# A change to a kernel

A Trainium2 kernel in Tile for eight cores. Each change is traced through the code before it is run; then its result is given, and at the end why.

## The inputs

From the reference program:

~~~python
D_MODEL = 1024
BATCH = 1
SEQ = 1024
DEPTH = 1
N_META = 16
BLOCK_Q = 128
EPS = 1e-6
NEG_INF = -1e30
SSM_WIDTH = D_MODEL // 2
SSM_GROUP = 16
SSM_GROUPS = SSM_WIDTH // SSM_GROUP
SSM_STATE = 64
DT_MIN = 1e-3
DT_MAX = 1e-1
ATT_HEADS = 4
QK_DIM = 64
V_DIM = 2 * QK_DIM
ATT_WIDTH = ATT_HEADS * V_DIM
QK_COLS = ATT_HEADS * 2 * QK_DIM
IN_COLS = SSM_WIDTH + 2 * QK_COLS + ATT_WIDTH + 2 * D_MODEL
SPLITS = (SSM_WIDTH,
          SSM_WIDTH + QK_COLS,
          SSM_WIDTH + 2 * QK_COLS,
          SSM_WIDTH + 2 * QK_COLS + ATT_WIDTH,
          SSM_WIDTH + 2 * QK_COLS + ATT_WIDTH + D_MODEL)
D_FF = ((8 * D_MODEL // 3 + 127) // 128) * 128
CONV_W = 3
kernel_name = 'hybrid_s5_diffattn_convffn_block'
~~~

## The kernel

This version passes the check below. Parts that the changes do not touch are left out, as marked.

~~~python
import math
from contextlib import ExitStack
import concourse.bass as bass
from concourse import mybir
BF = mybir.dt.bfloat16
F32 = mybir.dt.float32
HF = mybir.dt.float16
AF = mybir.ActivationFunctionType
ALU = mybir.AluOpType
AX = mybir.AxisListType
ALL = ("core_a", "core_b", "hbm")
GROUPS = [list(range(8))]
EPS = 1e-6
MAGIC = 12582912.0
TWO_PI = 6.2831845
def input_shard_spec():
    return {
        "ssm_a_re": (None, ALL, None),
        "ssm_a_im": (None, ALL, None),
        "ssm_log_dt": (None, ALL),
        "ssm_b_re": (None, ALL, None, None),
        "ssm_b_im": (None, ALL, None, None),
        "ssm_c_re": (None, ALL, None, None),
        "ssm_c_im": (None, ALL, None, None),
        "ssm_d": (None, ALL, None),
    }
def bc(ap, axis, n):
    a = ap.unsqueeze(axis)
    shape = list(a.shape)
    shape[axis] = n
    return a.broadcast_to(shape)
def kernel(tc, ins, outs):
    nc = tc.nc
    ET = mybir.EngineType
# ... lines 35 to 37 left out
    V, S, G, T = nc.vector, nc.scalar, nc.gpsimd, nc.tensor
    sy = nc.sync
    ds = bass.ds
    SET_EXP = "natural_log_exp_and_others"
    SET_GELU = "gelu_apprx_tanh_and_others"
# ... lines 43 to 46 left out
    const = st.enter_context(tc.tile_pool(name="const", bufs=1))
    wp = st.enter_context(tc.tile_pool(name="wp", bufs=1))
    early = ExitStack()
    e1 = early.enter_context(tc.tile_pool(name="early1", bufs=1))
    mid = ExitStack()
    ep = mid.enter_context(tc.tile_pool(name="mid", bufs=1, side="right"))
    ek = mid.enter_context(tc.tile_pool(name="midk", bufs=2, side="right"))
    ident = const.tile([128, 128], BF, name="ident")
    identh = const.tile([128, 128], HF, name="identh")
    ones_bf = const.tile([128, 128], BF, name="ones_bf")
    pA = const.tile([128, 8], F32, name="pA")
    pB = const.tile([128, 8], F32, name="pB")
    pD = const.tile([128, 10], F32, name="pD")
    pC = const.tile([128, 101], F32, name="pC")
    pf = const.tile([128, 1], F32, name="pf")
    epst = const.tile([128, 1], F32, name="epst")
    sub02 = const.tile([128, 1], F32, name="sub02")
    gqk = const.tile([68, 1], F32, name="gqk")
    nlam = const.tile([128, 1], F32, name="nlam")
    xown_m = const.tile([64, 2, 1024], BF, name="xown_m")
    xown_h = const.tile([2, 1024], BF, name="xown_h")
    hown = const.tile([128, 8, 2, 65], HF, name="hown")
    sigs = const.tile([128, 8, 130], HF, name="sigs")
    siga = const.tile([128, 8, 130], HF, name="siga")
    ysend = const.tile([128, 8, 2, 65], BF, name="ysend")
    yrecv = const.tile([128, 8, 2, 65], BF, name="yrecv")
    asend8 = const.tile([128, 8, 65], BF, name="asend8")
    arecv = const.tile([128, 8, 65], BF, name="arecv")
    KB = 1024
    rec = wp.tile([128, 8, 1024], HF, name="rec", offset=20 * KB)
    w_glu = wp.tile([128, 4, 512], BF, name="w_glu", offset=0)
    w_so = wp.tile([128, 4, 1024], BF, name="w_so", offset=4 * KB)
    w_ao = wp.tile([128, 4, 1024], BF, name="w_ao", offset=12 * KB)
    w_o = wp.tile([128, 8, 1024], BF, name="w_o", offset=20 * KB)
    hal_d = nc.dram_tensor("halo_rows", [8, 2, 1024], BF)
    wst = e1.tile([128, 8, 384], BF, name="wst")
    wqkvh = e1.tile([128, 8, 448], HF, name="wqkvh")
    xb = e1.tile([128, 1024], BF, name="xb")
    xm = e1.tile([16, 1024], BF, name="xm")
    hsend = e1.tile([128, 8, 128], HF, name="hsend")
    sqj = e1.tile([128, 1024], BF, name="sqj")
    xns = [e1.tile([128, 1024], HF, name="xn%d" % i) for i in range(2)]
    qk_ext = e1.tile([128, 9, 4, 68], HF, name="qk_ext")
    hnT = e1.tile([128, 8, 1040], HF, name="hnT")
    wu = e1.tile([128, 8, 64], BF, name="wu")
    w_g = e1.tile([128, 8, 2048], BF, name="w_g")
    Wt = e1.tile([128, 4, 28, 16], BF, name="Wt")
    TB = e1.tile([128, 4, 2, 8, 16], BF, name="TB")
    pa = e1.tile([128, 28, 16], F32, name="pa")
    pb = e1.tile([128, 28, 16], F32, name="pb")
    pag = [e1.tile([128, 8, 16], F32, name="pag%d" % i) for i in range(2)]
    scr = e1.tile([128, 520], F32, name="scr")
    nvec = e1.tile([128, 130], F32, name="nvec")
    prA = ep.tile([8, 128], BF, name="prA")
    prB = ep.tile([8, 128], BF, name="prB")
    prD = ep.tile([10, 128], BF, name="prD")
    prC = ep.tile([101, 128], BF, name="prC")
    ldt = ep.tile([128, 4], BF, name="ldt")
    bre = ep.tile([128, 4, 16], BF, name="bre")
    bim = ep.tile([128, 4, 16], BF, name="bim")
    crow = ep.tile([64, 2, 2, 64], BF, name="crow")
    S.dma_start(out=prA[:], in_=ins["norm1_g"][0].rearrange("(m p) -> m p", p=128))
    pid = nc.partition_id()
    par = pid % 2
# ... lines 111 to 115 left out
    G.affine_select(out=ident[:], in_=ident[:], compare_op=ALU.not_equal, fill=1.0, base=0,
                    pattern=[[-1, 128]], channel_multiplier=1)
# ... lines 118 to 121 left out
    EX = ep.tile([128, 44], F32, name="EX")
    sg = ep.tile([128, 44], F32, name="sg")
    posA = ep.tile([128, 9], F32, name="posA")
    nn = ep.tile([128, 1], F32, name="nn")
# ... lines 126 to 133 left out
    dif = ep.tile([128, 128], F32, name="dif")
    iota(dif[:], pattern=[[-1, 128]], base=0, channel_multiplier=1)
    IJ = ep.tile([128, 2, 128], BF, name="IJ")
# ... lines 137 to 166 left out
    for a in range(2):
        sy.dma_start(out=xown_m[:, a, :], in_=xs[a, ds(pid * 64, 64)])
    sy.dma_start(out=hal_d[0, :, :], in_=meta[14:16, :])
    sy.dma_start(out=hal_d[1:8, :, :], in_=x[0:896, :].rearrange("(r t) d -> r t d", t=128)[:, 126:128, :])
    wup = ins["w_up"][0].rearrange("(k p) (z n) -> p k z n", p=128, z=2)
    V.memset(epst[:], EPS)
    V.memset(ones_bf[:], 1.0)
    V.tensor_copy(identh[:], ident[:])
    c01 = ep.tile([128, 2], F32, name="c01")
    V.memset(c01[:, 0:1], 0.0)
    V.memset(c01[:, 1:2], 1.0)
    V.tensor_copy(pf[:], c01[:, ds(par, 1)])
    opf = ep.tile([128, 1], F32, name="opf")
    V.tensor_scalar(opf[:], pf[:], -1.0, 1.0, op0=ALU.mult, op1=ALU.add)
    slp = ep.tile([128, 4], F32, name="slp")
    for h in range(4):
        V.memset(slp[:, h:h + 1], 2.0 ** (-2.0 * (h + 1)))
    sl = ep.tile([128, 1], F32, name="sl")
    V.tensor_copy(sl[:], slp[:, ds(head, 1)])
    posB = ep.tile([128, 9], F32, name="posB")
    ind = ep.tile([128, 1], F32, name="ind")
    tmp1 = ep.tile([128, 1], F32, name="tmp1")
    V.memset(posA[:, 8:9], 0.0)
    V.tensor_scalar(posB[:, 0:4], bc(nn[:, 0], 1, 4), pf[:], None, op0=ALU.add)
    V.tensor_scalar(posB[:, 4:8], bc(nn[:, 0], 1, 4), opf[:], None, op0=ALU.add)
    V.tensor_scalar(ind[:], nn[:], 15.0, None, op0=ALU.is_gt)
    V.tensor_scalar(tmp1[:], pf[:], -2.0, -15.0, op0=ALU.mult, op1=ALU.add)
    V.scalar_tensor_tensor(tmp1[:], in0=tmp1[:], scalar=ind[:], in1=nn[:], op0=ALU.mult, op1=ALU.add)
    V.tensor_scalar(posB[:, 8:9], tmp1[:], pf[:], -16.0, op0=ALU.add, op1=ALU.add)
    V.tensor_scalar(posA[:], posA[:], sl[:], None, op0=ALU.mult)
    V.tensor_scalar(posB[:], posB[:], sl[:], None, op0=ALU.mult)
    masks = ep.tile([128, 2, 128], BF, name="masks")
    V.tensor_scalar(masks[:, 0, :], dif[:], 0.0, -1e30, op0=ALU.is_lt, op1=ALU.mult)
    V.tensor_scalar(dif[:], dif[:], opf[:], 0.0, op0=ALU.subtract, op1=ALU.is_lt)
    V.tensor_scalar(masks[:, 1, :], dif[:], -1e30, None, op0=ALU.mult)
    E_sw = ep.tile([128, 128], BF, name="E_sw")
    V.memset(sg[:], 1.0)
    V.memset(sg[:, 0:36:2], -1.0)
    V.memset(sg[:, 36:44], 0.0)
    V.scalar_tensor_tensor(EX[:], in0=sg[:], scalar=pf[:], in1=EX[:], op0=ALU.mult, op1=ALU.add)
    dmask = ep.tile([128, 28], F32, name="dmask")
    V.tensor_scalar(dmask[:], EX[:, 0:28], 0.0, None, op0=ALU.is_ge)
    V.tensor_scalar(EX[:], EX[:], 0.0, None, op0=ALU.max)
    ph0 = ep.tile([128, 1], F32, name="ph0")
    V.memset(ph0[0:64, :], 0.25)
    V.memset(ph0[64:128, :], 0.0)
    sgn = ep.tile([128, 1], F32, name="sgn")
    V.memset(sgn[0:64, :], 1.0)
    V.memset(sgn[64:128, :], -1.0)
    ps1 = ExitStack()
    pp = ps1.enter_context(tc.psum_pool(name="pp1", bufs=2))
    def ptile(pool, shape, dt, tag, bufs=None):
        return pool.tile(shape, dt, name=tag, tag=tag, **({"bufs": bufs} if bufs else {}))
    tpa = ptile(pp, [128, 8], BF, "w")
    T.transpose(tpa[:], prA[:], ident[0:8, 0:8])
    V.tensor_copy(pA[:], tpa[:])
    n1g = pA[:]
    n2g = pC[:, 88:96]
    glub = pC[:, 96:100]
    are = pB[:, 0:4]
    aim = pB[:, 4:8]
    dcol = pD[:, 0:4]
    kT = ep.tile([68, 2, 1040], HF, name="kT")
    qT = ep.tile([68, 2, 520], HF, name="qT")
    vt = ep.tile([128, 9, 192], BF, name="vt")
    hmeta = ep.tile([128, 8, 16], HF, name="hmeta")
    NP = lambda b: 16 if b == 8 else 128
    col0 = lambda b: (b // 4) * 520 + 8 + 128 * (b % 4)
    state = {}
    def norm(src, P, i):
        ss = ek.tile([128, 1], F32, name="ss")
        rr = ek.tile([128, 1], F32, name="rr")
        S.activation(sqj[:P, :], src[:P, :], AF.Square, accum_out=ss[:P, :])
        S.activation(rr[:P, :], ss[:P, :], AF.Ln, scale=1.0 / 1024, bias=epst[:P, :])
        S.activation(rr[:P, :], rr[:P, :], AF.Exp, scale=-0.5)
        xn = xns[i]
        V.tensor_scalar(xn[:P, :], src[:P, :], rr[:P, :], None, op0=ALU.mult)
        tp = ptile(pp, [128, 8, 128], HF, "tp", 1)
        for k in range(8):
            T.transpose(tp[:, k, :P], xn[:P, 128 * k:128 * k + 128], identh[:P, :P])
        return tp
    def fetch(b):
        R = (par if b < 4 else opar) * 4 + b % 4
        src = rec[:, ds(R, 1), :].rearrange("p a (k t) -> p (a k) t", k=8)
        return V.tensor_copy(hnT[:, :, col0(b):col0(b) + 128], src)
    def project(b):
        P = NP(b)
        own = b < 4 or b == 8
        f0, n0 = (0, 0) if own else (128, 2)
        qps = ptile(pp, [128, 448], F32, "mm", 3)
        for k in range(8):
            l = hmeta[:, k, :] if b == 8 else hnT[:, k, col0(b):col0(b) + 128]
            T.matmul(qps[:P, f0:448], lhsT=l, rhs=wqkvh[:, k, f0:448], start=(k == 0), stop=(k == 7))
        state[b] = (P, n0, own, qps)
    def qk_norm(b):
        P, n0, own, qps = state[b]
        qv = qps[:, 0:256].rearrange("p (a d) -> p a d", a=4)
        sq2 = ek.tile([128, 4, 64], F32, name="sq2", bufs=1)
        s4 = ek.tile([128, 4], F32, name="s4")
        S.activation(sq2[:P, n0:4], qv[:P, n0:4], AF.Square)
        V.tensor_reduce(s4[:P, n0:4], sq2[:P, n0:4], axis=AX.X, op=ALU.add)
        S.copy(vt[:P, b, :], qps[:P, 256:448])
        S.activation(s4[:P, n0:4], s4[:P, n0:4], AF.Ln, scale=1.0 / 64, bias=epst[:P, :])
        S.activation(s4[:P, n0:4], s4[:P, n0:4], AF.Exp, scale=-0.5)
        V.tensor_tensor(qk_ext[:P, b, n0:4, 0:64], qv[:P, n0:4], bc(s4[:P, n0:4], 2, 64), op=ALU.mult)
        tq = ptile(pp, [68, 4, 128], HF, "tq")
        for z in range(n0, 4):
            T.transpose(tq[:, z, :P], qk_ext[:P, b, z, :], identh[:P, :P])
        state[b] = tq
    def qk_out(b):
        tq = state[b]
        if b == 8:
            V.tensor_scalar(qT[:, :, 0:8], tq[:, 0:2, 0:8], gqk[:], None, op0=ALU.mult)
            V.tensor_copy(kT[:].rearrange("p j (o s) -> p j o s", o=2)[:, :, :, 0:8],
                          tq[:, 2:4, 0:16].rearrange("p j (o s) -> p j o s", o=2))
        else:
            c0 = col0(b)
            if b < 4:
                V.tensor_scalar(qT[:, :, c0:c0 + 128], tq[:, 0:2, :], gqk[:], None, op0=ALU.mult)
            V.tensor_copy(kT[:, :, c0:c0 + 128], tq[:, 2:4, :])
    ORDER = (8, 0, 4, 1, 5, 2, 6, 3, 7)
    tp = norm(xb, 128, 0)
    V.tensor_copy(hsend[:], tp[:])
    with tc.collective(replica_groups=GROUPS, shared_outs=[rec[:]], sems=1, stream="hn") as cc:
# ... lines 291 to 294 left out
    G.memset(qk_ext[:, :, 0:2, 64:66], 1.0)
    G.memset(qk_ext[:, :, 2:4, 66:68], 1.0)
    for j in range(2):
        G.tensor_scalar(qk_ext[:, :, j, 66], posA[:], -1.0, None, op0=ALU.mult)
        G.tensor_scalar(qk_ext[:, :, j, 67], posB[:], -1.0, None, op0=ALU.mult)
        G.tensor_copy(qk_ext[:, :, 2 + j, 64], posA[:])
        G.tensor_copy(qk_ext[:, :, 2 + j, 65], posB[:])
    Sel = ep.tile([128, 4, 224], BF, name="Sel")
    G.memset(Sel[:], 0.0)
    for m in range(4):
        G.tensor_copy(Sel[:, m, 96:128], ident[:, m:128:4])
    V.tensor_copy(E_sw[:], IJ[:, ds(par, 1), :].squeeze(1))
    def outer2(dst, e0, a0, e1_, a1, n, sub, e, A, B):
        e.tensor_tensor(A[:, 0:n, :], bc(e0, 2, 16), bc(a0, 1, n), op=ALU.mult)
        e.tensor_tensor(B[:, 0:n, :], bc(e1_, 2, 16), bc(a1, 1, n), op=ALU.mult)
        e.tensor_tensor(dst, A[:, 0:n, :], B[:, 0:n, :], op=ALU.subtract if sub else ALU.add)
    tpb_ = ptile(pp, [128, 8], BF, "w")
    T.transpose(tpb_[:], prB[:], ident[0:8, 0:8])
    V.tensor_copy(pB[:], tpb_[:])
    dt_ = ep.tile([128, 4], F32, name="dt_")
    S.activation(dt_[:], ldt[:], AF.Exp)
    adt = ep.tile([128, 4], F32, name="adt")
    V.tensor_tensor(adt[:], are, dt_[:], op=ALU.mult)
    th = ep.tile([128, 4], F32, name="th")
    rnd = ep.tile([128, 4], F32, name="rnd")
    V.tensor_tensor(th[:], aim, dt_[:], op=ALU.mult)
    V.tensor_scalar(th[:], th[:], 1.0 / (2.0 * math.pi), None, op0=ALU.mult)
    def frac(ap, scratch, e=V):
        e.tensor_scalar(scratch, ap, MAGIC, MAGIC, op0=ALU.add, op1=ALU.subtract)
        e.tensor_tensor(ap, ap, scratch, op=ALU.subtract)
    frac(th[:], rnd[:])
    th8 = ep.tile([128, 4], F32, name="th8")
    V.tensor_scalar(th8[:], th[:], 8.0, None, op0=ALU.mult)
    frac(th8[:], rnd[:])
    mag = ep.tile([128, 4, 44], F32, name="mag")
    Pt = ep.tile([128, 4, 44], F32, name="Pt")
    Qt = ep.tile([128, 4, 44], F32, name="Qt")
    sc44 = scr[:, 0:176].rearrange("p (g e) -> p g e", g=4)
    for g in range(4):
        S.activation(mag[:, g, :], EX[:], AF.Exp, scale=adt[:, g:g + 1])
        V.tensor_scalar(Pt[:, g, :], EX[:], th[:, g:g + 1], ph0[:], op0=ALU.mult, op1=ALU.add)
    V.tensor_scalar(Qt[:], Pt[:], 0.25, None, op0=ALU.add)
    frac(Pt[:], sc44)
    frac(Qt[:], sc44)
    rot = ep.tile([128, 2, 4, 130], F32, name="rot", tag="rot")
    rotC, rotS = rot[:, 0], rot[:, 1]
    scr3 = scr[:].rearrange("p (g e) -> p g e", g=4)
    def fold(k):
        if k in (2, 5):
            S.activation(wqkvh[:, k, 0:384], wst[:, k, :], AF.Copy, scale=n1g[:, k:k + 1])
        else:
            V.tensor_scalar(wqkvh[:, k, 0:384], wst[:, k, :], n1g[:, k:k + 1], None, op0=ALU.mult)
    for g in range(4):
        V.tensor_scalar(rotS[:, g, :], nvec[:], th8[:, g:g + 1], None, op0=ALU.mult)
    fold(0)
    V.tensor_scalar(scr3, rotS, MAGIC, MAGIC, op0=ALU.add, op1=ALU.subtract)
    fold(1)
    fold(2)
    V.tensor_tensor(rotS, rotS, scr3, op=ALU.subtract)
    fold(3)
    V.tensor_scalar(rotC, rotS, 0.25, None, op0=ALU.add)
    fold(4)
    fold(5)
    V.tensor_scalar(scr3, rotC, MAGIC, MAGIC, op0=ALU.add, op1=ALU.subtract)
    fold(6)
    V.tensor_tensor(rotC, rotC, scr3, op=ALU.subtract)
    fold(7)
    V.tensor_tensor(wqkvh[:, :, 384:448], wu[:], bc(n1g, 2, 64), op=ALU.mult)
    tp = norm(xm, 16, 1)
    V.tensor_copy(hmeta[:], tp[:, :, 0:16])
    V.tensor_copy(hnT[:].rearrange("p k (o s) -> p k o s", o=2)[:, :, :, 0:8],
                  tp[:, :, 0:16].rearrange("p k (o s) -> p k o s", o=2))
    for t in (Pt, Qt, rotS, rotC):
        S.activation(t[:], t[:], AF.Sin, scale=TWO_PI)
    S.preload_act_table_set(SET_EXP)
    tpd_ = ptile(pp, [128, 10], BF, "w")
    T.transpose(tpd_[:], prD[:], ident[0:10, 0:10])
    V.tensor_copy(pD[:], tpd_[:])
    V.memset(gqk[:], 1.0)
    V.tensor_tensor(gqk[0:64, :], pD[0:64, 4:5], pD[0:64, 5:6], op=ALU.mult)
    V.tensor_scalar(gqk[0:64, :], gqk[0:64, :], 0.125, None, op0=ALU.mult)
    c_r = ep.tile([128, 4, 16], F32, name="c_r")
    c_i = ep.tile([128, 4, 16], F32, name="c_i")
    for z, dst in ((0, c_r), (1, c_i)):
        tpc = ptile(pp, [128, 64], BF, "w")
        T.transpose(tpc[:], crow[:, z].rearrange("p a b -> p (a b)"), ident[0:64, 0:64])
        V.tensor_copy(dst[:].rearrange("p g c -> p (g c)"), tpc[:])
    NTAB = 6
    small = lambda n: ep.tile([128, 4], F32, name=n)
    lbr, lbi, den, f_r, f_i, t4 = [small(n) for n in ("lbr", "lbi", "den", "f_r", "f_i", "t4")]
    med = lambda n, dt=F32: ep.tile([128, 4, 16], dt, name=n)
    bbr, bbi, t64, crs, cis = [med(n) for n in ("bbr", "bbi", "t64", "crs", "cis")]
    CC = med("CC", BF)
    CT = ep.tile([128, 2, 4, 8, 16], BF, name="CT")
    Pm = ep.tile([128, 4, 28], F32, name="Pm")
    Qm = ep.tile([128, 4, 28], F32, name="Qm")
    todo = [
        lambda: V.tensor_tensor(Pt[:], Pt[:], mag[:], op=ALU.mult),
        lambda: V.tensor_tensor(Qt[:], Qt[:], mag[:], op=ALU.mult),
        lambda: V.tensor_scalar(lbr[0:64, :], Pt[0:64, :, 36], -1.0, None, op0=ALU.add),
        lambda: V.tensor_scalar(lbr[64:128, :], Qt[64:128, :, 36], -1.0, None, op0=ALU.add),
        lambda: V.tensor_scalar(lbi[0:64, :], Qt[0:64, :, 36], -1.0, None, op0=ALU.mult),
        lambda: V.tensor_copy(lbi[64:128, :], Pt[64:128, :, 36]),
        lambda: V.tensor_tensor(den[:], are, are, op=ALU.mult),
        lambda: V.tensor_tensor(t4[:], aim, aim, op=ALU.mult),
        lambda: V.tensor_tensor(den[:], den[:], t4[:], op=ALU.add),
        lambda: V.reciprocal(den[:], den[:]),
        lambda: V.tensor_tensor(f_r[:], lbr[:], are, op=ALU.mult),
        lambda: V.tensor_tensor(t4[:], lbi[:], aim, op=ALU.mult),
        lambda: V.tensor_tensor(f_r[:], f_r[:], t4[:], op=ALU.add),
        lambda: V.tensor_tensor(f_r[:], f_r[:], den[:], op=ALU.mult),
        lambda: V.tensor_tensor(f_i[:], lbi[:], are, op=ALU.mult),
        lambda: V.tensor_tensor(t4[:], lbr[:], aim, op=ALU.mult),
        lambda: V.tensor_tensor(f_i[:], f_i[:], t4[:], op=ALU.subtract),
        lambda: V.tensor_tensor(f_i[:], f_i[:], den[:], op=ALU.mult),
        lambda: V.tensor_tensor(bbr[:], bre[:], bc(f_r[:], 2, 16), op=ALU.mult),
        lambda: V.tensor_tensor(t64[:], bim[:], bc(f_i[:], 2, 16), op=ALU.mult),
        lambda: V.tensor_tensor(bbr[:], bbr[:], t64[:], op=ALU.subtract),
        lambda: V.tensor_tensor(bbi[:], bim[:], bc(f_r[:], 2, 16), op=ALU.mult),
        lambda: V.tensor_tensor(t64[:], bre[:], bc(f_i[:], 2, 16), op=ALU.mult),
        lambda: V.tensor_tensor(bbi[:], bbi[:], t64[:], op=ALU.add),
        lambda: V.tensor_scalar(crs[:], c_r[:], sgn[:], None, op0=ALU.mult),
        lambda: V.tensor_scalar(cis[:], c_i[:], sgn[:], None, op0=ALU.mult),
        lambda: V.tensor_copy(CC[0:64], c_r[0:64]),
        lambda: V.tensor_scalar(CC[64:128], c_i[64:128], -1.0, None, op0=ALU.mult),
        lambda: V.tensor_tensor(Pm[:], Pt[:, :, 0:28], bc(dmask[:], 1, 4), op=ALU.mult),
        lambda: V.tensor_tensor(Qm[:], Qt[:, :, 0:28], bc(dmask[:], 1, 4), op=ALU.mult),
    ]
    project(8)
    first = fetch(0)
    project(0)
    for i, b in enumerate(ORDER):
        if i + 2 < 9:
            fetch(ORDER[i + 2])
            project(ORDER[i + 2])
        qk_norm(b)
        if i:
            qk_out(ORDER[i - 1])
        for _ in range(NTAB):
            if todo:
                todo.pop(0)()
        if i == 4:
            for g in range(4):
                PB, QB = Pt[:, g, 28:36], Qt[:, g, 28:36]
                outer2(TB[:, g, 0], PB, bbr[:, g], QB, bbi[:, g], 8, False, G, *pag)
                outer2(TB[:, g, 1], PB, bbi[:, g], QB, bbr[:, g], 8, True, G, *pag)
            for g in range(4):
                PC, QC = Pt[:, g, 36:44], Qt[:, g, 36:44]
                outer2(CT[:, 0, g], PC, crs[:, g], QC, cis[:, g], 8, False, G, *pag)
                outer2(CT[:, 1, g], QC, crs[:, g], PC, cis[:, g], 8, True, G, *pag)
    qk_out(ORDER[8])
    lamp = ep.tile([64, 2], F32, name="lamp")
    V.tensor_tensor(lamp[:], pD[0:64, 6:10:2], pD[0:64, 7:10:2], op=ALU.mult)
    ones_f = ep.tile([64, 128], F32, name="ones_f")
    V.memset(ones_f[:], 1.0)
    lps = ptile(pp, [128, 2], F32, "w")
    T.matmul(lps[:], lhsT=ones_f[:], rhs=lamp[:], start=True, stop=True)
    lame = ep.tile([128, 2], F32, name="lame")
    S.activation(lame[:], lps[:], AF.Exp)
    V.tensor_tensor(nlam[:], lame[:, 1:2], lame[:, 0:1], op=ALU.subtract)
    V.tensor_scalar(nlam[:], nlam[:], -(0.8 - 0.6), None, op0=ALU.add)
    tpc_ = ptile(pp, [128, 102], BF, "w")
    T.transpose(tpc_[:, 0:101], prC[:], ident[0:101, 0:101])
    V.tensor_copy(pC[:], tpc_[:, 0:101])
    V.tensor_scalar(sub02[:], pC[:, 100:101], 1.0 - (0.8 - 0.6), None, op0=ALU.mult)
    for t in range(4):
        d = sy.dma_start(out=w_g[:, :, 512 * t:512 * t + 512], in_=wk[:, :, 2048 + 512 * t:2560 + 512 * t])
        if t == 0:
            tc.add_manual_dep(d.ins, first.ins.name,
# ... lines 464 to 473 left out
    ps2 = ExitStack()
    p2 = ps2.enter_context(tc.psum_pool(name="pp2", bufs=1, reuse_waits="tile"))
    w_ = lambda shape, dt: ptile(p2, shape, dt, "w", 3)
    kv = kT[:].rearrange("p j (o s) -> p j o s", o=2)
# ... lines 478 to 481 left out
    trip = [(0, 3), (3, 6), (6, 8)]
    def gate(z, t):
        a, b = trip[t]
        dst = (sigs, siga)[z]
        gp = ptile(p2, [128, 3, 130], F32, "g", 1)
        for m in range(a, b):
            for k in range(8):
                c0 = z * 1024 + m * 128
                T.matmul(gp[:, m - a, :], lhsT=w_g[:, k, c0:c0 + 128], rhs=hv[:, k, :], start=(k == 0), stop=(k == 7))
        S.copy(dst[:, a:b, :], gp[:, 0:b - a, :])
    U = ep.tile([128, 4, 130], BF, name="U")
    def ssm1():
        u_sb = ep.tile([128, 4, 8, 16], BF, name="u_sb", tag="uy")
        u_m = ep.tile([2, 4, 8, 16], BF, name="u_m")
# ... lines 496 to 513 left out
    BT = ep.tile([128, 4, 2, 128], BF, name="BT")
    Mt = ep.tile([128, 4, 128], BF, name="Mt")
    zt = ep.tile([128, 4, 130], F32, name="zt")
    zs = ep.tile([128, 4, 130], F32, name="zs", tag="zy")
    Rt = ep.tile([128, 4, 130], F32, name="Rt")
    V1 = ep.tile([128, 4, 131], BF, name="V1")
    V2 = ep.tile([128, 4, 131], BF, name="V2")
    def ssm2():
        tpb = w_([128, 8, 128], BF)
        for g in range(4):
# ... lines 524 to 553 left out
        V.tensor_tensor(V2[:, :, 1:131], Rt[:], rotS[:], op=ALU.mult)
    def a2a(recv_t, send_t, stream):
        with tc.collective(replica_groups=GROUPS, shared_outs=[recv_t], sems=1, stream=stream) as cc:
            (sem,) = cc.sems
            inc = cc.remote_dma_broadcast_einops(recv_t, send_t, remote_sem=sem, rearrange="R P S F -> S P R F")
            cc.wait_inc(sem, inc, acquire=[recv_t])
    def ssm3():
        ypad = ep.tile([65, 2, 8, 2, 64], BF, name="ypad", tag="rot")
        yg = ep.tile([65, 2, 8, 64], BF, name="yg", tag="uy")
        yTt = ep.tile([128, 2, 520], BF, name="yTt", tag="zy")
# ... lines 564 to 590 left out
    msS = ep.tile([128, 5, 2, 16], F32, name="msS")
    mxm = ep.tile([128, 5, 2], F32, name="mxm")
    def att_meta():
        msf = ptile(p2, [128, 5, 2, 16], F32, "g", 1)
        for i in range(-1, 4):
            M = 8 if i < 0 else 128
# ... lines 597 to 605 left out
    def att_scores(i):
        M = 8 if i < 0 else 128
        q0 = 0 if i < 0 else 8 + 128 * i
        nb = i + 1
        W = 128 * nb
        mx = ek.tile([128, 2], F32, name="mx") if nb else mxm[:, 0, :]
        ls = ek.tile([128, 2, 2], F32, name="ls")
        pm = ek.tile([128, 2, 16], BF, name="pm")
        msf = msS[:, i + 1]
        ptj = []
        for j in range(2):
            if nb:
# ... lines 618 to 625 left out
                pt = ek.tile([128, 2, 512], BF, name="pt%d" % j, bufs=2)
# ... lines 627 to 629 left out
        rl = ek.tile([128, 2], F32, name="rl")
# ... lines 631 to 636 left out
        dg = ek.tile([128, 2, 128], BF, name="dg")
# ... lines 638 to 640 left out
    def att_out(i):
        M = 8 if i < 0 else 128
# ... lines 643 to 645 left out
        wTm = ek.tile([16, 128], BF, name="wTm")
# ... lines 647 to 649 left out
        wT = ek.tile([128, 2, 4, 128], BF, name="wT")
# ... lines 651 to 667 left out
        osq = ek.tile([128, 128], F32, name="osq")
        oss = ek.tile([128, 1], F32, name="oss")
# ... lines 670 to 672 left out
        on = ek.tile([128, 128], BF, name="on")
# ... lines 674 to 711 left out
    lp = late.enter_context(tc.tile_pool(name="late", bufs=1, reuse_waits="tile"))
    lr = late.enter_context(tc.tile_pool(name="lateR", bufs=1, side="right", reuse_waits="tile"))
    ps4 = ExitStack()
    p4 = ps4.enter_context(tc.psum_pool(name="pp4", bufs=5, reuse_waits="tile"))
    p4d = ps4.enter_context(tc.psum_pool(name="pp4d", bufs=3, reuse_waits="tile"))
    w_up = []
    for c in range(11):
        t = lp.tile([128, 8, 2, 256], BF, name="w_up%d" % c, offset=8 * KB * c)
# ... lines 720 to 724 left out
    for c in range(2):
        t = lr.tile([128, 22, 512], BF, name="w_dn%d" % c)
# ... lines 727 to 729 left out
    h2T = lp.tile([128, 8, 130], BF, name="h2T", offset=B0)
    h2g = lp.tile([128, 8, 130], BF, name="h2g", offset=B0 + 2112)
    mix = lp.tile([128, 8, 130], BF, name="mix", offset=B0 + 4224)
    y512 = lp.tile([128, 4, 130], BF, name="y512", offset=B0 + 6336)
    y2 = lp.tile([128, 4, 130], BF, name="y2", offset=B0 + 7392)
    h2s = lp.tile([128, 8, 130], BF, name="h2s", offset=B0 + 8448)
    hf_ = lp.tile([128, 22, 128], BF, name="hf_", offset=B0 + 6336)
    r2 = lp.tile([128, 130], F32, name="r2", offset=B0 + 12000)
    hb = lp.tile([128, 4], F32, name="hb", offset=B0 + 12544)
    fin = lp.tile([128, 1024], BF, name="fin", offset=B0 + 12576)
    lk = lambda shape, dt, name, off, sz: [lp.tile(shape, dt, name="%s%d" % (name, i), offset=B0 + off + sz * i)
# ... lines 741 to 745 left out
    every = lp.tile([128, 8, 1024], BF, name="every", offset=0)
# ... lines 747 to 802 left out
    ups = {}
    def ffn_up(m):
        wt = w_up[m // 2]
        c0 = (m % 2) * 128
        ap_ = ptile(p4, [128, 2, 130], F32, "a")
        for z in range(2):
            for k in range(8):
                T.matmul(ap_[:, z, :], lhsT=wt[:, k, z, c0:c0 + 128], rhs=h2g[:, k, :], start=(k == 0), stop=(k == 7))
        cv = cv_[m % 3]
        S.activation(cv[:], ap_[:, 0, 2:130], AF.Identity, scale=cw(2, m), bias=pC[:, 66 + m:67 + m])
        V.scalar_tensor_tensor(cv[:], in0=ap_[:, 0, 1:129], scalar=cw(1, m), in1=cv[:], op0=ALU.mult, op1=ALU.add)
        V.scalar_tensor_tensor(cv[:], in0=ap_[:, 0, 0:128], scalar=cw(0, m), in1=cv[:], op0=ALU.mult, op1=ALU.add)
        ups[m] = (ap_, cv)
    def ffn_act(m):
        ap_, cv = ups[m]
        gl = gl_[m % 3]
        S.activation(gl[:], cv[:], AF.Gelu_apprx_tanh)
        V.tensor_tensor(hf_[:, m, :], gl[:], ap_[:, 1, 2:130], op=ALU.mult)
# ... lines 821 to 826 left out
    for c, (c0, n) in enumerate(((0, 512), (512, 256), (768, 256))):
# ... lines 828 to 847 left out
~~~

## The check

Each version is built for the chip and then run in the instruction-level simulator with its race detector on. The run must end, and the outputs must be finite and agree with the reference within bounds. A version can fail by a data race, a semaphore race, a deadlock, NaN or inf, wrong values, a read of memory that it has not written, or a refusal by the build. The simulator fills memory that was never written with NaN and refuses most reads of bytes that still belong to an earlier tile. Tile gives a tile its slot at its first write; tiles of one tag take their slots in the order in which the code first writes them, while other ready work may be reordered; a deadlock over slots is found when the kernel is built. The race detector takes semaphore waits and drains, with what follows from them, as order. Queue order serves between TensorE's matmuls and transposes, except in the row-tile case below; on another engine it does not order a compute instruction's write after an earlier compute instruction's read, whatever the distance. It also counts as data races, when nothing orders them, two engines on one PSUM bank and 32-partition quadrant, reads included; two matmuls from different row tiles of one tiling mode into one bank and quadrant; and two Pool instructions in which different Q7 cores both read or both write the same 16 partitions, the cores being counted from each operand's start partition. A wait on an engine's compute instruction covers its earlier compute instructions. Most reads of SBUF or PSUM bytes last written under another tensor's name are refused, padding included.

## Change 1, to the kernel above

~~~diff
--- before.py
+++ after.py
@@ -170,6 +170,8 @@
     sy.dma_start(out=hal_d[1:8, :, :], in_=x[0:896, :].rearrange("(r t) d -> r t d", t=128)[:, 126:128, :])
     wup = ins["w_up"][0].rearrange("(k p) (z n) -> p k z n", p=128, z=2)
     V.memset(epst[:], EPS)
+    hpi = ep.tile([128, 1], F32, name="hpi")
+    V.memset(hpi[:], TWO_PI / 4)
     V.memset(ones_bf[:], 1.0)
     V.tensor_copy(identh[:], ident[:])
     c01 = ep.tile([128, 2], F32, name="c01")
@@ -196,30 +198,21 @@
     V.tensor_scalar(posA[:], posA[:], sl[:], None, op0=ALU.mult)
     V.tensor_scalar(posB[:], posB[:], sl[:], None, op0=ALU.mult)
     masks = ep.tile([128, 2, 128], BF, name="masks")
-    V.tensor_scalar(masks[:, 0, :], dif[:], 0.0, -1e30, op0=ALU.is_lt, op1=ALU.mult)
-    V.tensor_scalar(dif[:], dif[:], opf[:], 0.0, op0=ALU.subtract, op1=ALU.is_lt)
-    V.tensor_scalar(masks[:, 1, :], dif[:], -1e30, None, op0=ALU.mult)
-    E_sw = ep.tile([128, 128], BF, name="E_sw")
+    dmask = ep.tile([128, 28], F32, name="dmask")
+    ph0 = ep.tile([128, 1], F32, name="ph0")
+    sgn = ep.tile([128, 1], F32, name="sgn")
     V.memset(sg[:], 1.0)
     V.memset(sg[:, 0:36:2], -1.0)
     V.memset(sg[:, 36:44], 0.0)
-    V.scalar_tensor_tensor(EX[:], in0=sg[:], scalar=pf[:], in1=EX[:], op0=ALU.mult, op1=ALU.add)
-    dmask = ep.tile([128, 28], F32, name="dmask")
-    V.tensor_scalar(dmask[:], EX[:, 0:28], 0.0, None, op0=ALU.is_ge)
-    V.tensor_scalar(EX[:], EX[:], 0.0, None, op0=ALU.max)
-    ph0 = ep.tile([128, 1], F32, name="ph0")
     V.memset(ph0[0:64, :], 0.25)
     V.memset(ph0[64:128, :], 0.0)
-    sgn = ep.tile([128, 1], F32, name="sgn")
     V.memset(sgn[0:64, :], 1.0)
     V.memset(sgn[64:128, :], -1.0)
+    E_sw = ep.tile([128, 128], BF, name="E_sw")
     ps1 = ExitStack()
     pp = ps1.enter_context(tc.psum_pool(name="pp1", bufs=2))
     def ptile(pool, shape, dt, tag, bufs=None):
         return pool.tile(shape, dt, name=tag, tag=tag, **({"bufs": bufs} if bufs else {}))
-    tpa = ptile(pp, [128, 8], BF, "w")
-    T.transpose(tpa[:], prA[:], ident[0:8, 0:8])
-    V.tensor_copy(pA[:], tpa[:])
     n1g = pA[:]
     n2g = pC[:, 88:96]
     glub = pC[:, 96:100]
@@ -253,45 +246,62 @@
         P = NP(b)
         own = b < 4 or b == 8
         f0, n0 = (0, 0) if own else (128, 2)
-        qps = ptile(pp, [128, 448], F32, "mm", 3)
+        qps = ptile(pp, [128, 448], F32, "mm", 4)
         for k in range(8):
             l = hmeta[:, k, :] if b == 8 else hnT[:, k, col0(b):col0(b) + 128]
             T.matmul(qps[:P, f0:448], lhsT=l, rhs=wqkvh[:, k, f0:448], start=(k == 0), stop=(k == 7))
         state[b] = (P, n0, own, qps)
-    def qk_norm(b):
-        P, n0, own, qps = state[b]
-        qv = qps[:, 0:256].rearrange("p (a d) -> p a d", a=4)
-        sq2 = ek.tile([128, 4, 64], F32, name="sq2", bufs=1)
-        s4 = ek.tile([128, 4], F32, name="s4")
-        S.activation(sq2[:P, n0:4], qv[:P, n0:4], AF.Square)
-        V.tensor_reduce(s4[:P, n0:4], sq2[:P, n0:4], axis=AX.X, op=ALU.add)
-        S.copy(vt[:P, b, :], qps[:P, 256:448])
-        S.activation(s4[:P, n0:4], s4[:P, n0:4], AF.Ln, scale=1.0 / 64, bias=epst[:P, :])
-        S.activation(s4[:P, n0:4], s4[:P, n0:4], AF.Exp, scale=-0.5)
-        V.tensor_tensor(qk_ext[:P, b, n0:4, 0:64], qv[:P, n0:4], bc(s4[:P, n0:4], 2, 64), op=ALU.mult)
-        tq = ptile(pp, [68, 4, 128], HF, "tq")
-        for z in range(n0, 4):
-            T.transpose(tq[:, z, :P], qk_ext[:P, b, z, :], identh[:P, :P])
-        state[b] = tq
-    def qk_out(b):
-        tq = state[b]
-        if b == 8:
+    def qk_norm(bs):
+        P = NP(bs[0])
+        nz = 4 if len(bs) == 1 else 6
+        sq2 = scr[:, 0:384].rearrange("p (a d) -> p a d", a=6)
+        s4 = ek.tile([128, 6], F32, name="s4")
+        spans = []
+        for b, o in zip(bs, (0, 4)):
+            _, n0, own, qps = state[b]
+            n = 4 - n0
+            qv = qps[:, 0:256].rearrange("p (a d) -> p a d", a=4)
+            spans.append((b, n0, o, n, qps, qv))
+            S.activation(sq2[:P, o:o + n], qv[:P, n0:4], AF.Square)
+        V.tensor_reduce(s4[:P, 0:nz], sq2[:P, 0:nz], axis=AX.X, op=ALU.add)
+        for b, n0, o, n, qps, qv in spans:
+            S.copy(vt[:P, b, :], qps[:P, 256:448])
+        S.activation(s4[:P, 0:nz], s4[:P, 0:nz], AF.Ln, scale=1.0 / 64, bias=epst[:P, :])
+        S.activation(s4[:P, 0:nz], s4[:P, 0:nz], AF.Exp, scale=-0.5)
+        for b, n0, o, n, qps, qv in spans:
+            V.tensor_tensor(qk_ext[:P, b, n0:4, 0:64], qv[:P, n0:4], bc(s4[:P, o:o + n], 2, 64), op=ALU.mult)
+        tq = ptile(pp, [68, 6, 128], HF, "tq", 2)
+        for b, n0, o, n, qps, qv in spans:
+            for z in range(n0, 4):
+                T.transpose(tq[:, o + z - n0, :P], qk_ext[:P, b, z, :], identh[:P, :P])
+        state[bs] = tq
+    kvo = kT[:].rearrange("p j (o s) -> p o j s", o=2)
+    def qk_out(bs):
+        tq = state[bs]
+        if len(bs) == 1:
             V.tensor_scalar(qT[:, :, 0:8], tq[:, 0:2, 0:8], gqk[:], None, op0=ALU.mult)
-            V.tensor_copy(kT[:].rearrange("p j (o s) -> p j o s", o=2)[:, :, :, 0:8],
-                          tq[:, 2:4, 0:16].rearrange("p j (o s) -> p j o s", o=2))
+            for o in range(2):
+                V.tensor_copy(kvo[:, o, :, 0:8], tq[:, 2:4, 8 * o:8 * o + 8])
         else:
-            c0 = col0(b)
-            if b < 4:
-                V.tensor_scalar(qT[:, :, c0:c0 + 128], tq[:, 0:2, :], gqk[:], None, op0=ALU.mult)
-            V.tensor_copy(kT[:, :, c0:c0 + 128], tq[:, 2:4, :])
-    ORDER = (8, 0, 4, 1, 5, 2, 6, 3, 7)
+            c0 = col0(bs[0])
+            V.tensor_scalar(qT[:, :, c0:c0 + 128], tq[:, 0:2, :], gqk[:], None, op0=ALU.mult)
+            V.tensor_copy(kvo[:, :, :, c0:c0 + 128], tq[:, 2:6, :].rearrange("p (o j) s -> p o j s", o=2))
     tp = norm(xb, 128, 0)
+    tpa = ptile(pp, [128, 8], BF, "w", 1)
+    T.transpose(tpa[:], prA[:], ident[0:8, 0:8])
+    V.scalar_tensor_tensor(EX[:], in0=sg[:], scalar=pf[:], in1=EX[:], op0=ALU.mult, op1=ALU.add)
+    V.tensor_scalar(masks[:, 0, :], dif[:], 0.0, -1e30, op0=ALU.is_lt, op1=ALU.mult)
+    V.tensor_scalar(dmask[:], EX[:, 0:28], 0.0, None, op0=ALU.is_ge)
+    V.tensor_scalar(dif[:], dif[:], opf[:], 0.0, op0=ALU.subtract, op1=ALU.is_lt)
+    V.tensor_scalar(EX[:], EX[:], 0.0, None, op0=ALU.max)
     V.tensor_copy(hsend[:], tp[:])
     with tc.collective(replica_groups=GROUPS, shared_outs=[rec[:]], sems=1, stream="hn") as cc:
         (sem,) = cc.sems
         inc = cc.remote_dma_broadcast_einops(rec[:], hsend[:].rearrange("p k t -> p (k t)"), remote_sem=sem,
                                              repeat="R p f -> S p R f")
         cc.wait_inc(sem, inc, acquire=[rec[:]])
+    V.tensor_copy(pA[:], tpa[:])
+    G.tensor_tensor(wqkvh[:, :, 384:448], wu[:], bc(n1g, 2, 64), op=ALU.mult)
     G.memset(qk_ext[:, :, 0:2, 64:66], 1.0)
     G.memset(qk_ext[:, :, 2:4, 66:68], 1.0)
     for j in range(2):
@@ -303,39 +313,23 @@
     G.memset(Sel[:], 0.0)
     for m in range(4):
         G.tensor_copy(Sel[:, m, 96:128], ident[:, m:128:4])
-    V.tensor_copy(E_sw[:], IJ[:, ds(par, 1), :].squeeze(1))
+    G.tensor_copy(E_sw[:], IJ[:, ds(par, 1), :].squeeze(1))
     def outer2(dst, e0, a0, e1_, a1, n, sub, e, A, B):
         e.tensor_tensor(A[:, 0:n, :], bc(e0, 2, 16), bc(a0, 1, n), op=ALU.mult)
         e.tensor_tensor(B[:, 0:n, :], bc(e1_, 2, 16), bc(a1, 1, n), op=ALU.mult)
         e.tensor_tensor(dst, A[:, 0:n, :], B[:, 0:n, :], op=ALU.subtract if sub else ALU.add)
-    tpb_ = ptile(pp, [128, 8], BF, "w")
+    tpb_ = ptile(pp, [128, 8], BF, "w", 1)
     T.transpose(tpb_[:], prB[:], ident[0:8, 0:8])
     V.tensor_copy(pB[:], tpb_[:])
     dt_ = ep.tile([128, 4], F32, name="dt_")
-    S.activation(dt_[:], ldt[:], AF.Exp)
     adt = ep.tile([128, 4], F32, name="adt")
-    V.tensor_tensor(adt[:], are, dt_[:], op=ALU.mult)
     th = ep.tile([128, 4], F32, name="th")
     rnd = ep.tile([128, 4], F32, name="rnd")
-    V.tensor_tensor(th[:], aim, dt_[:], op=ALU.mult)
-    V.tensor_scalar(th[:], th[:], 1.0 / (2.0 * math.pi), None, op0=ALU.mult)
-    def frac(ap, scratch, e=V):
-        e.tensor_scalar(scratch, ap, MAGIC, MAGIC, op0=ALU.add, op1=ALU.subtract)
-        e.tensor_tensor(ap, ap, scratch, op=ALU.subtract)
-    frac(th[:], rnd[:])
     th8 = ep.tile([128, 4], F32, name="th8")
-    V.tensor_scalar(th8[:], th[:], 8.0, None, op0=ALU.mult)
-    frac(th8[:], rnd[:])
     mag = ep.tile([128, 4, 44], F32, name="mag")
     Pt = ep.tile([128, 4, 44], F32, name="Pt")
     Qt = ep.tile([128, 4, 44], F32, name="Qt")
     sc44 = scr[:, 0:176].rearrange("p (g e) -> p g e", g=4)
-    for g in range(4):
-        S.activation(mag[:, g, :], EX[:], AF.Exp, scale=adt[:, g:g + 1])
-        V.tensor_scalar(Pt[:, g, :], EX[:], th[:, g:g + 1], ph0[:], op0=ALU.mult, op1=ALU.add)
-    V.tensor_scalar(Qt[:], Pt[:], 0.25, None, op0=ALU.add)
-    frac(Pt[:], sc44)
-    frac(Qt[:], sc44)
     rot = ep.tile([128, 2, 4, 130], F32, name="rot", tag="rot")
     rotC, rotS = rot[:, 0], rot[:, 1]
     scr3 = scr[:].rearrange("p (g e) -> p g e", g=4)
@@ -344,30 +338,51 @@
             S.activation(wqkvh[:, k, 0:384], wst[:, k, :], AF.Copy, scale=n1g[:, k:k + 1])
         else:
             V.tensor_scalar(wqkvh[:, k, 0:384], wst[:, k, :], n1g[:, k:k + 1], None, op0=ALU.mult)
+    S.activation(dt_[:], ldt[:], AF.Exp)
+    V.tensor_tensor(adt[:], are, dt_[:], op=ALU.mult)
+    V.tensor_tensor(th[:], aim, dt_[:], op=ALU.mult)
+    for g in range(4):
+        S.activation(mag[:, g, :], EX[:], AF.Exp, scale=adt[:, g:g + 1])
+    fold(2)
+    fold(5)
+    fold(0)
+    V.tensor_scalar(th[:], th[:], 1.0 / (2.0 * math.pi), None, op0=ALU.mult)
+    fold(1)
+    V.tensor_scalar(rnd[:], th[:], MAGIC, MAGIC, op0=ALU.add, op1=ALU.subtract)
+    fold(3)
+    V.tensor_tensor(th[:], th[:], rnd[:], op=ALU.subtract)
+    fold(4)
+    V.tensor_scalar(th8[:], th[:], 8.0, None, op0=ALU.mult)
+    for g in range(2):
+        V.tensor_scalar(Pt[:, g, :], EX[:], th[:, g:g + 1], ph0[:], op0=ALU.mult, op1=ALU.add)
+    V.tensor_scalar(rnd[:], th8[:], MAGIC, MAGIC, op0=ALU.add, op1=ALU.subtract)
+    for g in range(2, 4):
+        V.tensor_scalar(Pt[:, g, :], EX[:], th[:, g:g + 1], ph0[:], op0=ALU.mult, op1=ALU.add)
+    V.tensor_tensor(th8[:], th8[:], rnd[:], op=ALU.subtract)
+    V.tensor_scalar(sc44, Pt[:], MAGIC, MAGIC, op0=ALU.add, op1=ALU.subtract)
+    fold(6)
+    V.tensor_tensor(Pt[:], Pt[:], sc44, op=ALU.subtract)
+    fold(7)
+    V.scalar_tensor_tensor(Qt[:], in0=Pt[:], scalar=-1.0, in1=Pt[:], op0=ALU.mult, op1=ALU.max)
+    tp = norm(xm, 16, 1)
     for g in range(4):
         V.tensor_scalar(rotS[:, g, :], nvec[:], th8[:, g:g + 1], None, op0=ALU.mult)
-    fold(0)
     V.tensor_scalar(scr3, rotS, MAGIC, MAGIC, op0=ALU.add, op1=ALU.subtract)
-    fold(1)
-    fold(2)
+    V.tensor_copy(hmeta[:], tp[:, :, 0:16])
     V.tensor_tensor(rotS, rotS, scr3, op=ALU.subtract)
-    fold(3)
-    V.tensor_scalar(rotC, rotS, 0.25, None, op0=ALU.add)
-    fold(4)
-    fold(5)
-    V.tensor_scalar(scr3, rotC, MAGIC, MAGIC, op0=ALU.add, op1=ALU.subtract)
-    fold(6)
-    V.tensor_tensor(rotC, rotC, scr3, op=ALU.subtract)
-    fold(7)
-    V.tensor_tensor(wqkvh[:, :, 384:448], wu[:], bc(n1g, 2, 64), op=ALU.mult)
-    tp = norm(xm, 16, 1)
-    V.tensor_copy(hmeta[:], tp[:, :, 0:16])
     V.tensor_copy(hnT[:].rearrange("p k (o s) -> p k o s", o=2)[:, :, :, 0:8],
                   tp[:, :, 0:16].rearrange("p k (o s) -> p k o s", o=2))
-    for t in (Pt, Qt, rotS, rotC):
-        S.activation(t[:], t[:], AF.Sin, scale=TWO_PI)
+    V.scalar_tensor_tensor(rotC, in0=rotS, scalar=-1.0, in1=rotS, op0=ALU.mult, op1=ALU.max)
+    for t, z, b in ((Pt, TWO_PI, 0.0), (Qt, -TWO_PI, hpi[:]), (rotS, TWO_PI, 0.0), (rotC, -TWO_PI, hpi[:])):
+        S.activation(t[:], t[:], AF.Sin, scale=z, bias=b)
     S.preload_act_table_set(SET_EXP)
-    tpd_ = ptile(pp, [128, 10], BF, "w")
+    project(8)
+    first = fetch(0)
+    project(0)
+    fetch(4)
+    project(4)
+    fetch(1)
+    tpd_ = ptile(pp, [128, 10], BF, "w", 1)
     T.transpose(tpd_[:], prD[:], ident[0:10, 0:10])
     V.tensor_copy(pD[:], tpd_[:])
     V.memset(gqk[:], 1.0)
@@ -376,10 +391,9 @@
     c_r = ep.tile([128, 4, 16], F32, name="c_r")
     c_i = ep.tile([128, 4, 16], F32, name="c_i")
     for z, dst in ((0, c_r), (1, c_i)):
-        tpc = ptile(pp, [128, 64], BF, "w")
+        tpc = ptile(pp, [128, 64], BF, "w", 1)
         T.transpose(tpc[:], crow[:, z].rearrange("p a b -> p (a b)"), ident[0:64, 0:64])
         V.tensor_copy(dst[:].rearrange("p g c -> p (g c)"), tpc[:])
-    NTAB = 6
     small = lambda n: ep.tile([128, 4], F32, name=n)
     lbr, lbi, den, f_r, f_i, t4 = [small(n) for n in ("lbr", "lbi", "den", "f_r", "f_i", "t4")]
     med = lambda n, dt=F32: ep.tile([128, 4, 16], dt, name=n)
@@ -388,75 +402,80 @@
     CT = ep.tile([128, 2, 4, 8, 16], BF, name="CT")
     Pm = ep.tile([128, 4, 28], F32, name="Pm")
     Qm = ep.tile([128, 4, 28], F32, name="Qm")
-    todo = [
-        lambda: V.tensor_tensor(Pt[:], Pt[:], mag[:], op=ALU.mult),
-        lambda: V.tensor_tensor(Qt[:], Qt[:], mag[:], op=ALU.mult),
-        lambda: V.tensor_scalar(lbr[0:64, :], Pt[0:64, :, 36], -1.0, None, op0=ALU.add),
-        lambda: V.tensor_scalar(lbr[64:128, :], Qt[64:128, :, 36], -1.0, None, op0=ALU.add),
-        lambda: V.tensor_scalar(lbi[0:64, :], Qt[0:64, :, 36], -1.0, None, op0=ALU.mult),
-        lambda: V.tensor_copy(lbi[64:128, :], Pt[64:128, :, 36]),
-        lambda: V.tensor_tensor(den[:], are, are, op=ALU.mult),
-        lambda: V.tensor_tensor(t4[:], aim, aim, op=ALU.mult),
-        lambda: V.tensor_tensor(den[:], den[:], t4[:], op=ALU.add),
-        lambda: V.reciprocal(den[:], den[:]),
-        lambda: V.tensor_tensor(f_r[:], lbr[:], are, op=ALU.mult),
-        lambda: V.tensor_tensor(t4[:], lbi[:], aim, op=ALU.mult),
-        lambda: V.tensor_tensor(f_r[:], f_r[:], t4[:], op=ALU.add),
-        lambda: V.tensor_tensor(f_r[:], f_r[:], den[:], op=ALU.mult),
-        lambda: V.tensor_tensor(f_i[:], lbi[:], are, op=ALU.mult),
-        lambda: V.tensor_tensor(t4[:], lbr[:], aim, op=ALU.mult),
-        lambda: V.tensor_tensor(f_i[:], f_i[:], t4[:], op=ALU.subtract),
-        lambda: V.tensor_tensor(f_i[:], f_i[:], den[:], op=ALU.mult),
-        lambda: V.tensor_tensor(bbr[:], bre[:], bc(f_r[:], 2, 16), op=ALU.mult),
-        lambda: V.tensor_tensor(t64[:], bim[:], bc(f_i[:], 2, 16), op=ALU.mult),
-        lambda: V.tensor_tensor(bbr[:], bbr[:], t64[:], op=ALU.subtract),
-        lambda: V.tensor_tensor(bbi[:], bim[:], bc(f_r[:], 2, 16), op=ALU.mult),
-        lambda: V.tensor_tensor(t64[:], bre[:], bc(f_i[:], 2, 16), op=ALU.mult),
-        lambda: V.tensor_tensor(bbi[:], bbi[:], t64[:], op=ALU.add),
-        lambda: V.tensor_scalar(crs[:], c_r[:], sgn[:], None, op0=ALU.mult),
-        lambda: V.tensor_scalar(cis[:], c_i[:], sgn[:], None, op0=ALU.mult),
-        lambda: V.tensor_copy(CC[0:64], c_r[0:64]),
-        lambda: V.tensor_scalar(CC[64:128], c_i[64:128], -1.0, None, op0=ALU.mult),
-        lambda: V.tensor_tensor(Pm[:], Pt[:, :, 0:28], bc(dmask[:], 1, 4), op=ALU.mult),
-        lambda: V.tensor_tensor(Qm[:], Qt[:, :, 0:28], bc(dmask[:], 1, 4), op=ALU.mult),
-    ]
-    project(8)
-    first = fetch(0)
-    project(0)
-    for i, b in enumerate(ORDER):
-        if i + 2 < 9:
-            fetch(ORDER[i + 2])
-            project(ORDER[i + 2])
-        qk_norm(b)
-        if i:
-            qk_out(ORDER[i - 1])
-        for _ in range(NTAB):
-            if todo:
-                todo.pop(0)()
-        if i == 4:
-            for g in range(4):
-                PB, QB = Pt[:, g, 28:36], Qt[:, g, 28:36]
-                outer2(TB[:, g, 0], PB, bbr[:, g], QB, bbi[:, g], 8, False, G, *pag)
-                outer2(TB[:, g, 1], PB, bbi[:, g], QB, bbr[:, g], 8, True, G, *pag)
-            for g in range(4):
-                PC, QC = Pt[:, g, 36:44], Qt[:, g, 36:44]
-                outer2(CT[:, 0, g], PC, crs[:, g], QC, cis[:, g], 8, False, G, *pag)
-                outer2(CT[:, 1, g], QC, crs[:, g], PC, cis[:, g], 8, True, G, *pag)
-    qk_out(ORDER[8])
+    V.tensor_tensor(den[:], are, are, op=ALU.mult)
+    V.tensor_tensor(t4[:], aim, aim, op=ALU.mult)
+    V.tensor_tensor(den[:], den[:], t4[:], op=ALU.add)
+    V.reciprocal(den[:], den[:])
+    G.tensor_tensor(Pt[:], Pt[:], mag[:], op=ALU.mult)
+    G.tensor_tensor(Qt[:], Qt[:], mag[:], op=ALU.mult)
+    G.tensor_scalar(lbr[0:64, :], Pt[0:64, :, 36], -1.0, None, op0=ALU.add)
+    G.tensor_scalar(lbr[64:128, :], Qt[64:128, :, 36], -1.0, None, op0=ALU.add)
+    G.tensor_scalar(lbi[0:64, :], Qt[0:64, :, 36], -1.0, None, op0=ALU.mult)
+    G.tensor_copy(lbi[64:128, :], Pt[64:128, :, 36])
+    G.tensor_tensor(f_r[:], lbr[:], are, op=ALU.mult)
+    G.tensor_tensor(t4[:], lbi[:], aim, op=ALU.mult)
+    G.tensor_tensor(f_r[:], f_r[:], t4[:], op=ALU.add)
+    G.tensor_tensor(f_r[:], f_r[:], den[:], op=ALU.mult)
+    G.tensor_tensor(f_i[:], lbi[:], are, op=ALU.mult)
+    G.tensor_tensor(t4[:], lbr[:], aim, op=ALU.mult)
+    G.tensor_tensor(f_i[:], f_i[:], t4[:], op=ALU.subtract)
+    G.tensor_tensor(f_i[:], f_i[:], den[:], op=ALU.mult)
+    G.tensor_tensor(bbr[:], bre[:], bc(f_r[:], 2, 16), op=ALU.mult)
+    G.tensor_tensor(t64[:], bim[:], bc(f_i[:], 2, 16), op=ALU.mult)
+    G.tensor_tensor(bbr[:], bbr[:], t64[:], op=ALU.subtract)
+    G.tensor_tensor(bbi[:], bim[:], bc(f_r[:], 2, 16), op=ALU.mult)
+    G.tensor_tensor(t64[:], bre[:], bc(f_i[:], 2, 16), op=ALU.mult)
+    G.tensor_tensor(bbi[:], bbi[:], t64[:], op=ALU.add)
+    G.tensor_scalar(crs[:], c_r[:], sgn[:], None, op0=ALU.mult)
+    G.tensor_scalar(cis[:], c_i[:], sgn[:], None, op0=ALU.mult)
+    G.tensor_copy(CC[0:64], c_r[0:64])
+    G.tensor_scalar(CC[64:128], c_i[64:128], -1.0, None, op0=ALU.mult)
+    G.tensor_tensor(Pm[:], Pt[:, :, 0:28], bc(dmask[:], 1, 4), op=ALU.mult)
+    G.tensor_tensor(Qm[:], Qt[:, :, 0:28], bc(dmask[:], 1, 4), op=ALU.mult)
+    for g in range(4):
+        PB, QB = Pt[:, g, 28:36], Qt[:, g, 28:36]
+        outer2(TB[:, g, 0], PB, bbr[:, g], QB, bbi[:, g], 8, False, G, *pag)
+        outer2(TB[:, g, 1], PB, bbi[:, g], QB, bbr[:, g], 8, True, G, *pag)
+    for g in range(4):
+        PC, QC = Pt[:, g, 36:44], Qt[:, g, 36:44]
+        outer2(CT[:, 0, g], PC, crs[:, g], QC, cis[:, g], 8, False, G, *pag)
+        outer2(CT[:, 1, g], QC, crs[:, g], PC, cis[:, g], 8, True, G, *pag)
+    qk_norm((8,))
+    project(1)
+    fetch(5)
+    qk_norm((0, 4))
+    project(5)
+    qk_out((8,))
+    fetch(2)
+    fetch(6)
+    qk_norm((1, 5))
+    project(2)
+    project(6)
+    qk_out((0, 4))
+    fetch(3)
+    fetch(7)
+    qk_norm((2, 6))
+    project(3)
+    project(7)
+    qk_out((1, 5))
     lamp = ep.tile([64, 2], F32, name="lamp")
     V.tensor_tensor(lamp[:], pD[0:64, 6:10:2], pD[0:64, 7:10:2], op=ALU.mult)
     ones_f = ep.tile([64, 128], F32, name="ones_f")
     V.memset(ones_f[:], 1.0)
-    lps = ptile(pp, [128, 2], F32, "w")
+    lps = ptile(pp, [128, 2], F32, "w", 1)
     T.matmul(lps[:], lhsT=ones_f[:], rhs=lamp[:], start=True, stop=True)
     lame = ep.tile([128, 2], F32, name="lame")
     S.activation(lame[:], lps[:], AF.Exp)
     V.tensor_tensor(nlam[:], lame[:, 1:2], lame[:, 0:1], op=ALU.subtract)
     V.tensor_scalar(nlam[:], nlam[:], -(0.8 - 0.6), None, op0=ALU.add)
-    tpc_ = ptile(pp, [128, 102], BF, "w")
+    tpc_ = ptile(pp, [128, 102], BF, "w", 1)
     T.transpose(tpc_[:, 0:101], prC[:], ident[0:101, 0:101])
     V.tensor_copy(pC[:], tpc_[:, 0:101])
+    V.tensor_scalar(masks[:, 1, :], dif[:], -1e30, None, op0=ALU.mult)
     V.tensor_scalar(sub02[:], pC[:, 100:101], 1.0 - (0.8 - 0.6), None, op0=ALU.mult)
+    qk_norm((3, 7))
+    qk_out((2, 6))
+    qk_out((3, 7))
     for t in range(4):
         d = sy.dma_start(out=w_g[:, :, 512 * t:512 * t + 512], in_=wk[:, :, 2048 + 512 * t:2560 + 512 * t])
         if t == 0:
~~~

### Trace

1. The hunks, in order.
   - `hpi`, a [128,1] F32 tile of `ep`, is set to `TWO_PI / 4`.
   - The `masks`, `dif`, `EX`, `dmask` and `tpa` work moves behind `norm(xb, 128, 0)`.
   - `"mm"` goes to 4 slots, `"tq"` stays at 2 with a [68,6,128] tile, `"w"` drops to 1.
   - `qk_norm` and `qk_out` take tuples of blocks; `sq2` becomes a view of `scr`.
   - The copy into `pA` follows the collective; the `wu` product and `E_sw` go to `G`.
   - The phase arithmetic is interleaved with `fold`; the cosine now uses an absolute value.
   - `project` and `fetch` are unrolled; the `todo` list becomes straight code, mostly on `G`.
   - `masks[:, 1, :]` is written late.

2. PSUM space. `"tq"` takes 6*128*2 = 1536 B, `"mm"` 448*4 = 1792 B and `"tp"` 8*128*2 = 2048 B, each within one 2 KiB bank. The slots are w 1, tp 1, mm 4, tq 2, so 8 of 8 banks. The old version also had 2+1+3+2 = 8. The pool fits.

3. Can the `"mm"` ring deadlock? Projects 8, 0, 4, 1 take slots 0 to 3. `project(5)` needs slot 0, freed by `qk_norm((8,))`, which stands earlier. `project(2)` and `project(6)` need slots 1 and 2, freed by `qk_norm((0, 4))`. `project(3)` and `project(7)` need slots 3 and 0, freed by `qk_norm((1, 5))`. Every release precedes its user in the code, so there is no cycle.

4. The `"tq"` ring. (8,) takes slot 0, (0,4) slot 1. (1,5) needs slot 0 after `qk_out((8,))`, (2,6) needs slot 1 after `qk_out((0, 4))`, (3,7) needs slot 0 after `qk_out((1, 5))`. All of these are printed in that order. The `"w"` tile is read by a copy, or by `S.activation(lame[:], lps[:], AF.Exp)`, before the next `"w"` tile is written. `"tp"` is emptied into `hsend` before `norm(xm, 16, 1)`.

5. Indices in the pairs. For (0,4), block 0 has `n0=0, o=0, n=4` and block 4 has `n0=2, o=4, n=2`. Block 4's `qps` is written from column 128, and `qv[:P, 2:4]` starts at 128, so nothing unwritten is read. Transposes fill `tq` 0..3 and 4..5. `tq[:, 2:6, :]` split as (o j) gives block 0's keys, then block 4's. `kvo` at `c0 = 8` is column 8 for o=0 and 528 for o=1, which is `col0(4)`. For (3,7), `c0 = 392` ends at 520, the exact end. The meta case puts `8 * o:8 * o + 8` in each half. `sq2` needs 384 of the 520 columns of `scr`, and its writes follow the last `scr3` reader under Tile's tracking.

6. Fetches: 0, 4, 1, 5, 2, 6, 3, 7 each precede their project. `first` is still the returned copy of block 0.

7. Phase values. `rnd` is rewritten from `th8` only after `th` has consumed it. `Pt` for g = 0..3 uses the reduced `th`. After reduction `Pt` lies in [-0.5, 0.5]. `Qt = max(-Pt, Pt)` is formed before the Sin overwrites `Pt`. Then sin(π/2 − 2π|p|) equals cos(2πp), the old `Qt` value. `rotC` is likewise formed before `rotS` is overwritten. `hpi` is a [128,1] bias written by its memset. The values hold.

8. Moved mask work. `masks[:, 0, :]` reads `dif` before `dif` is overwritten; `dmask` reads `EX` before the max with 0; `mag` reads `EX` after it. `masks[:, 1, :]` reads the second `dif`. `pA` is copied before `n1g` is used on `G`. Columns 384:448 of `wqkvh` do not meet `fold`'s 0:384.

9. The work sent to Pool. None of its operands is in PSUM: `c_r`, `c_i` and `pB` are SBUF copies. In this respect the operands are legal. Which Q7 cores touch which partitions? Most instructions cover 0..127, so core 4 serves 64..79. The following start at 64, where cores counted from the start partition make core 0 serve 64..79:
   `G.tensor_scalar(lbr[64:128, :], Qt[64:128, :, 36], ...)`, `G.tensor_copy(lbi[64:128, :], Pt[64:128, :, 36])`, `G.tensor_scalar(CC[64:128], c_i[64:128], ...)`.
   The old version had these on `V`, where no such rule applies.

10. Is each of these separated by a wait from full-width neighbours? First case: the `lbr[64:128]` instruction reads `Qt`, just written at full width, so its dependency supplies a wait covering both products. `f_r = lbr * are` depends on the `lbr` writes, but not on the `lbi[64:128]` copy issued after them. That copy reads and writes 64..79 through core 0 while `f_r` reads and writes 64..79 through core 4. The next instruction, `t4 = lbi * aim`, is the first to need `lbi`; that wait comes too late for `f_r`.

11. Second case: `cis` reads `c_i[:]` and writes at full width. `CC[0:64]` and `CC[64:128]` follow; neither reads `cis`. `CC[64:128]` reads `c_i[64:128]` with core 0 where `cis` read the same bytes with core 4. These two reads of `c_i`, in SBUF, create no data dependency for Tile to turn into a wait. After it, `G.tensor_tensor(Pm[:], Pt[:, :, 0:28], bc(dmask[:], 1, 4), ...)` reads `Pt` and `dmask`, neither produced by the `CC` instructions, and both read and write 64..79 with core 4.

12. Does the Pool queue order them? The Trainium skill's GPSIMD engine reference states that consecutive Pool instructions are not a barrier between Q7 cores: a core starts the next instruction once its own share is done. Core 4 has no share in `CC[64:128]`, so it may enter `Pm` while core 0 still works on 64..79. The check counts precisely this as a data race. Moving instructions about would not obviously help, as the surrounding Pool work is full-width and mostly independent of `CC`. A builder that added waits for this pattern would close it, but no printed line does.

13. Remaining places. The collective still gets `hsend` before its wait. Removed names `todo`, `ORDER`, `NTAB` and `frac` have no later use in the printed lines. SBUF loses `sq2` and gains only `hpi` and a wider `s4`.

14. Weighing: slots, indices and trigonometry close. The half-partition instructions on `G` remain, with unordered pairs at `lbi[64:128]` against `f_r`, and at `CC[64:128]` against `cis` and `Pm`. The forecast is a data race between Q7 cores, met first at `lbi[64:128]` and `f_r`. The doubt left is whether the builder orders such pairs by itself.

Verdict before the run: it fails with a data race (chance of passing: 24 in 100).

### Result

The version passed the check.

## Why change 1 passed

A near version was refused by the build:

~~~text
ValueError: Not enough space for pool "midk" with 17.0625 kb per partition, max_allocated=0 in MemoryType.SB. There was 17.03125 kb per partition left
Pool allocated at kernel.py:53
~~~

From that version to this one (the hunks that bear on the fault; 2 others are left out):

~~~diff
--- before.py
+++ after.py
@@ -171,4 +171,6 @@
     wup = ins["w_up"][0].rearrange("(k p) (z n) -> p k z n", p=128, z=2)
     V.memset(epst[:], EPS)
+    hpi = ep.tile([128, 1], F32, name="hpi")
+    V.memset(hpi[:], TWO_PI / 4)
     V.memset(ones_bf[:], 1.0)
     V.tensor_copy(identh[:], ident[:])
@@ -253,5 +255,5 @@
         P = NP(bs[0])
         nz = 4 if len(bs) == 1 else 6
-        sq2 = ek.tile([128, 6, 64], F32, name="sq2", bufs=1)
+        sq2 = scr[:, 0:384].rearrange("p (a d) -> p a d", a=6)
         s4 = ek.tile([128, 6], F32, name="s4")
         spans = []
~~~

The place that refused the near version is SBUF. The deciding rule comes from the message: the near version was refused because pool `midk` wanted 17.0625 KiB per partition and 17.03125 KiB was left, short by 0.03125 KiB, or 32 bytes. There `sq2` was `ek.tile([128, 6, 64], F32, name="sq2", bufs=1)`, 6*64*4 = 1536 bytes, against 1024 for the old `[128, 4, 64]` tile.

The line that keeps this version right is `sq2 = scr[:, 0:384].rearrange("p (a d) -> p a d", a=6)`. It uses 1536 of the 2080 bytes of `scr`, which exists already, so `midk` gives all 1536 back. `hpi` costs `mid` 4 bytes, 32 if padded. The shortage of 32 becomes a margin of about 1472 bytes, if nothing else in these pools differs. Because `scr` keeps its name, later squares follow its phase-reduction readers as ordinary tracked accesses.

The other risk is Pool work starting at partition 64, such as `G.tensor_copy(lbi[64:128, :], Pt[64:128, :, 36])`. The detector checks that core overlap and reported none, so the pairs were ordered or kept apart. No printed line adds a wait; likely the builder does. Whether one was added, and which, is not shown by any run.

The trace in hindsight. Steps 10 to 12 and 14 went wrong only in their conclusion, that nothing keeps the pairs apart. The overlap is counted correctly: the copy into `lbi[64:128, :]` puts core 0 on partitions 64 to 79, where `f_r` uses core 4, and no data dependency joins them. From there step 12 took "no printed line" adding a wait to mean that no wait exists. In Tile code the waits between compute instructions are generated and normally not printed, so that absence proves nothing; step 14 named this doubt, yet the forecast was set on the race. That consecutive Pool instructions are not a barrier between Q7 cores is real on trn2, as the Trainium skill's GPSIMD engine reference supports.

Step 13 went past the tight place with "SBUF loses `sq2` and gains only `hpi` and a wider `s4`". The direction is right, but no bytes were counted: 1024 bytes of old `sq2` leave `midk`, and `s4` grows from 16 to 24 bytes. That sum showed a net saving before the run. The other counts hold on recounting: 8 PSUM banks, the `"mm"` and `"tq"` slots, columns 392 to 520.

To carry over. When elementwise work moves to Pool in Tile code, do not read a missing printed wait as a missing wait; and when a scratch tile is widened or moved into another tile, add up the bytes its pool gains or loses.
